# A change to a kernel

A Trainium2 kernel in raw Bass. Each change is traced through the code before it is run; then its result is given, and at the end why.

## The inputs

From the reference program:

~~~python
D_MODEL = 1024
BATCH = 1
SEQ = 512
DEPTH = 1
MIX_WIDTH = D_MODEL
ATTN_WIDTH = D_MODEL // 2
GDN_WIDTH = MIX_WIDTH - ATTN_WIDTH
DIFF_HEAD_DIM = 128
DIFF_QK_DIM = DIFF_HEAD_DIM // 2
DIFF_HEADS = ATTN_WIDTH // DIFF_HEAD_DIM
ATTN_BLOCK = 128
GDN_HEAD_DIM = 128
GDN_HEADS = GDN_WIDTH // GDN_HEAD_DIM
CONV_WIDTH = 4
GDN_CHUNK = 64
IN_COLS = 3 * ATTN_WIDTH + 4 * GDN_WIDTH + 2 * GDN_HEADS
N_KEYS = 128
N_EXPERTS = N_KEYS * N_KEYS
PEER_HEADS = 8
PEER_TOPK = 16
PEER_KEY_DIM = 256
PEER_HALF = PEER_KEY_DIM // 2
PEER_BLOCK = 128
MOD_CHUNKS = 6
NORM_EPS = 1e-6
NEG_INF = -1e30
kernel_name = "hymba_diffattn_gdn_peer_layer"
_drawn_inputs = setup_inputs
def setup_inputs(seed: int = 0) -> dict:
    key = jax.random.key(seed)
    ks = jax.random.split(key, 24)
    D = D_MODEL
    def nrm(k, shape, scale):
        return jax.random.normal(k, shape, jnp.float32) * scale
    dt = jnp.exp(jax.random.uniform(ks[10], (DEPTH, GDN_HEADS), jnp.float32,
                                    minval=math.log(1e-3), maxval=math.log(1e-1)))
    return {
        "x": nrm(ks[0], (BATCH, SEQ, D), 1.0),
        "c": nrm(ks[1], (BATCH, D), 1.0),
        "w_mod": nrm(ks[2], (DEPTH, D, MOD_CHUNKS * D), 0.5 * D ** -0.5),
        "b_mod": nrm(ks[3], (DEPTH, MOD_CHUNKS * D), 0.01),
        "pre_mix_gain": 1.0 + nrm(ks[4], (DEPTH, D), 0.02),
        "post_mix_gain": 1.0 + nrm(ks[5], (DEPTH, D), 0.02),
        "pre_ffn_gain": 1.0 + nrm(ks[6], (DEPTH, D), 0.02),
        "post_ffn_gain": 1.0 + nrm(ks[7], (DEPTH, D), 0.02),
        "w_in": nrm(ks[8], (DEPTH, D, IN_COLS), D ** -0.5),
        "conv_w": nrm(ks[9], (DEPTH, CONV_WIDTH, 3 * GDN_WIDTH), CONV_WIDTH ** -0.5),
        "a_log": jnp.log(jax.random.uniform(ks[11], (DEPTH, GDN_HEADS), jnp.float32,
                                             minval=1.0, maxval=16.0)),
        "dt_bias": dt + jnp.log(-jnp.expm1(-dt)),
        "lambda_q1": nrm(ks[12], (DEPTH, DIFF_QK_DIM), 0.1),
        "lambda_k1": nrm(ks[13], (DEPTH, DIFF_QK_DIM), 0.1),
        "lambda_q2": nrm(ks[14], (DEPTH, DIFF_QK_DIM), 0.1),
        "lambda_k2": nrm(ks[15], (DEPTH, DIFF_QK_DIM), 0.1),
        "attn_norm_gain": 1.0 + nrm(ks[16], (DEPTH, DIFF_HEAD_DIM), 0.02),
        "gdn_norm_gain": 1.0 + nrm(ks[17], (DEPTH, GDN_HEAD_DIM), 0.02),
        "w_out": nrm(ks[18], (DEPTH, MIX_WIDTH, D), MIX_WIDTH ** -0.5),
        "w_query": nrm(ks[19], (DEPTH, D, PEER_HEADS * PEER_KEY_DIM), D ** -0.5),
        "sub_keys": nrm(ks[20], (DEPTH, PEER_HEADS, 2, N_KEYS, PEER_HALF), PEER_HALF ** -0.5),
        "expert_down": nrm(ks[21], (DEPTH, N_EXPERTS, D), D ** -0.5),
        "expert_up": nrm(ks[22], (DEPTH, N_EXPERTS, D), D ** -0.5),
    }
def setup_inputs(seed=0):
    import zlib
    import numpy as np
    out = dict(_drawn_inputs(seed))
    spreads = {}
    factors = {'post_ffn_gain': 8.0, 'lambda_q2': 4.591, 'gdn_norm_gain': 3.018}
    for name, (base, spread) in spreads.items():
        noise = np.random.default_rng([zlib.crc32(name.encode()), seed]).standard_normal(out[name].shape)
        drawn = base * np.exp(spread * noise) if base else spread * noise
        out[name] = __import__('jax').numpy.asarray(drawn.astype(out[name].dtype))
    for name, factor in factors.items():
        out[name] = (out[name] * factor).astype(out[name].dtype)
    return out
~~~

## The kernel

This version passes the check below. Parts that the changes do not touch are left out, as marked.

~~~python
import math
from contextlib import ExitStack
import concourse.bass as bass
from concourse import mybir
F32 = mybir.dt.float32
F32R = mybir.dt.float32r
BF16 = mybir.dt.bfloat16
I32 = mybir.dt.int32
U32 = mybir.dt.uint32
ALU = mybir.AluOpType
ACT = mybir.ActivationFunctionType
AX_X = mybir.AxisListType.X
P = 128
D = 1024
SEQ = 512
KD = D // P
NB = SEQ // P
# ... lines 18 to 25 stand in the diff
LAMBDA_INIT = 0.8 - 0.6 * math.exp(0.0)
PH = 8
TOPK = 16
N_TILES = 128
T_VA, T_Z, T_KQ, T_GDN, T_OUT, T_QUERY = 0, 4, 8, 16, 28, 36
SLOT0 = T_KQ + 2
N_MOD = 48
# ... lines 33 to 42 left out
ROWS = 8
# ... lines 44 to 55 left out
def build(nc, x, c, mod_tiles, mod_bias_col, gain_cols, in_tiles,
# ... lines 57 to 62 left out
    with ExitStack() as ctx:
# ... lines 64 to 74 left out
        ident = at("ident", [P, P], F32)
# ... lines 76 to 94 left out
        kdec = at("kdec", [P, NB, 512], F32)
# ... lines 96 to 99 left out
        onat = at("onat", [P, NB, D], F32, cursor[0] - 4 * D * 4)
# ... lines 101 to 109 left out
        qkvT = at("qkvT", [P, 12, SEQ], F32)
        u = at("u", [P, NB, 512], F32, cursor[0] - 4 * SEQ * 4)
        t_base = cursor[0]
        Tm = at("Tm", [P, NB, 512], F32)
        TT = at("TT", [P, NB, 512], F32)
        PM = at("PM", [P, NB, 512], F32)
# ... lines 116 to 121 left out
        wk = at("wk", [P, 4, 512], F32, t_base + 2 * 512 * 4)
        vbeta = at("vbeta", [P, NB, 512], F32, after_t)
        c_row = at("c_row", [P, D], F32, after_t + D * 4)
        masks = at("masks", [P, 10, P], F32)
        state = at("state", [P, 512], F32)
        vnew = at("vnew", [P, 512], F32)
        ones = at("ones", [P, P], F32, cursor[0] - 512 * 4)
        mrow = at("mrow", [P, 576], F32, cursor[0] + 3 * P * 4)
        gsm = at("gsm", [P, 288], F32)
# ... lines 131 to 137 left out
        LT = at("LT", [P, NB, 512], F32, acts)
        LM = at("LM", [P, NB, 512], F32)
        QKT = at("QKT", [P, NB, 512], F32)
        wT = at("wT", [P, NB, 512], F32)
# ... lines 142 to 144 left out
        M_NOT_STRICT, M_NOT_U, M_U, M_FIRST, MT = 0, 1, 2, 3, 4
        M_STRICT = M_NOT_U
        def mask4(m):
            return masks[:, m, :].unsqueeze(1).to_broadcast([P, H, P])
        def by_head(ap):
            return ap.rearrange("p (h n) -> p h n", h=H)
# ... lines 151 to 159 left out
        rx = small[:, 56:60]
        G_BETA, G_Y, G_AY, G_SP, G_CUM, G_EXP, G_DEC, G_BEXP, G_LOG = range(9)
        QK_STEPS = (4, 5, 6, 7)
        VK_STEPS = (9, 11, 13, 15)
        V_STEPS = (1, 2, 4, 6)
        L2_ORDER = (4, 5, 6, 7, 0, 1, 2, 3)
        ROW_BANK = [0, 2, 3, 1]
        SUM_BANK = [2, 3, 4, 5, 6, 4, 5, 6]
        def g16(i):
            return gsm[:, 16 * i:16 * i + 16]
        g_last = gsm[:, 144:176]
        o_ms = gsm[:, 176:208]
        def heads(g0):
            return o_ms.rearrange("p (b g) -> p b g", b=NB)[:, :, g0:g0 + 4]
        alog4 = gsm[:, 208:212]
        dt4 = gsm[:, 212:216]
        bank = [ctx.enter_context(nc.psum_tensor(f"bank{i}", [P, 512], F32)) for i in range(8)]
        cursor[0] = phase
        S = at("S", [P, NB, 2 * PH, P], F32)
        keys = at("keys", [P, 2 * PH, P], F32)
        qTs = at("qTs", [P, 2, SEQ], F32)
# ... lines 181 to 220 left out
        rows = at("rows", [P, ROWS, D], F32, phase + 32 * 1024)
# ... lines 222 to 285 left out
        s_tc = sem("inv_T_transpose_copied")
        s_tm = sem("inv_T_updated")
        s_tr = sem("inv_T_transposed")
# ... lines 289 to 295 left out
        s_pp = sem("inv_P")
        s_pc = sem("inv_P_copied")
        s_tt = sem("inv_update")
        s_td = sem("inv_T_ready")
# ... lines 300 to 304 left out
        s_osq = sem("gdn_head_squares")
        s_asq = sem("attn_head_squares_then_roots")
        s_ams = sem("attn_mean_squares_then_inverse_roots")
        s_ona = sem("attn_heads_normed")
        s_wS = sem("scan_wS")
        s_vn = sem("scan_vnew")
# ... lines 311 to 313 left out
        s_oc = sem("scan_out_copied")
        s_oms = sem("head_mean_squares")
        s_omr = sem("head_roots")
# ... lines 317 to 482 left out
        def _(pool):
            g = nc.gpsimd
            g.memset(ident[:], 0.0)
# ... lines 486 to 498 left out
            g.affine_select(out=ident[:], in_=ident[:], compare_op=ALU.not_equal, fill=1.0, base=0,
                            pattern=[[-1, P]], channel_multiplier=1).then_inc(s_pool, 1)
            def lo(n, j):
                pool.wait_ge(s_hi, n + 1)
                g.tensor_tensor(wlo[:, j % SPLIT, :], raw[:, j % RAW, :],
                                whi[:, j % SPLIT, :].bitcast(F32), ALU.subtract).then_inc(s_lo, 1)
# ... lines 505 to 508 left out
            def by_head(ap):
                return ap.rearrange("p (h n) -> p h n", h=H)
# ... lines 511 to 514 left out
            for t in range(NB):
                q = qkvT[:, 0:H, t * P:(t + 1) * P]
                last = g.tensor_tensor(q, q, by_head(egT[:, t, :]), ALU.mult)
            last.then_inc(s_qg, 1)
            pool.wait_ge(s_uw, NB)
            for c in range(NCH - 1):
                pool.wait_ge(s_st, c + 1)
# ... lines 522 to 531 stand in the diff
            lows(T_OUT, T_QUERY)
            pool.wait_ge(s_xr, 16 * NB)
            for b in (0, 2):
                pool.wait_ge(s_yg, b // 2 + 1)
                g.tensor_tensor(xn[:, b, :], xn[:, b, :], xs2[:, b, :], ALU.add).then_inc(s_x1[b], 1)
            lows(T_QUERY, T_DOWN)
            for n in range(T_DOWN, T_DOWN + 2):
                pool.wait_ge(s_hi, n + 1)
                g.tensor_tensor(wlo4[:, n % WSLOT, :], raw[:, n % RAW, :],
                                whi4[:, n % WSLOT, :].bitcast(F32), ALU.subtract).then_inc(s_lo, 1)
# ... lines 542 to 564 left out
            def gather_rows(q):
                for k in range(q * APICK, (q + 1) * APICK):
                    if k >= ROWS:
                        pool.wait_ge(s_axpy, k - ROWS + 1)
                    g.indirect_dma_start(
                        out=rows[:, k % ROWS, :], out_offset=None, in_=expert_rows,
# ... lines 571 to 585 left out
        def _(act):
            sc = nc.scalar
            def hi(n):
                raw_wait(act, n)
                if n >= T_DOWN:
                    sc.copy(whi4[:, n % WSLOT, :], raw[:, n % RAW, :]).then_inc(s_hi, 1)
# ... lines 592 to 594 left out
                sc.copy(whi[:, n % SPLIT, :], raw[:, n % RAW, :]).then_inc(s_hi, 1)
# ... lines 596 to 598 left out
            for b in range(NB):
                sc.activation(qkvT[:, 0:2, :], xn[:, b, :].rearrange("p (a n) -> p a n", a=2),
# ... lines 601 to 603 left out
            sc.activation(rstd, rstd, ACT.Sqrt).then_inc(s_rt, 1)
# ... lines 605 to 609 left out
            sc.copy(baw_hi[:], baw[:]).then_inc(s_bas, 1)
            act.wait_ge(s_xij, 1)
            def shifted(half, buf):
                for k in range(KD + 1):
# ... lines 614 to 621 left out
                    if k >= 1:
                        if half == 0:
                            act.wait_ge(s_hf, k)
                        elif k % 2:
# ... lines 626 to 628 left out
                        sc.copy(act_hi[:, k - 1, :], buf[:, (k - 1) % 4, :]).then_inc(s_hhi, 1)
                    if half == 0 and k in (1, 3, 5, 7):
                        hi((k - 1) // 2)
            shifted(0, wk)
# ... lines 633 to 635 left out
            for b in range(NB):
                sc.copy(va[:, b, :], bank[b][:]).then_inc(s_nat, 1)
# ... lines 638 to 654 left out
            sc.activation(g16(G_BETA), g16(G_BETA), ACT.Exp, scale=-1.0)
            sc.activation(g16(G_SP), g16(G_AY), ACT.Exp, scale=-1.0)
            sc.activation(alog4, alog4, ACT.Exp)
            sc.drain()
            sc.activation(g16(G_SP), g16(G_SP), ACT.Ln, bias=1.0).then_inc(s_lame, 1)
# ... lines 660 to 667 left out
            def copy_t(i):
# ... lines 669 to 672 left out
                sc.copy(pT[:, i % 2, 0:n], bank[6][:, 0:n]).then_inc(s_ptc, 1)
            for s in range(T_OUT - SLOT0):
# ... lines 675 to 681 left out
                if s in (10, 14):
                    g = (s - 10) // 4
                    act.wait_ge(s_conv, 4 * g + 4)
                    sc.activation(qkvT[:, 4 * g:4 * g + 4, :], qkvT[:, 4 * g:4 * g + 4, :],
# ... lines 686 to 689 left out
                    for n in range(4 * g, 4 * g + 4):
                        sc.activation(l2r[:, n, :], qkvT[:, n, :], ACT.Square).then_inc(s_sq, 1)
# ... lines 692 to 710 left out
            for t in range(NB):
                sc.activation(QKT[:, t, :], QKT[:, t, :], ACT.Exp)
            sc.activation(g16(G_EXP), g16(G_CUM), ACT.Exp)
            sc.activation(g16(G_DEC), g16(G_DEC), ACT.Exp)
            sc.activation(g_last, g_last, ACT.Exp).then_inc(s_de, 1)
            for t in range(NB):
                act.wait_ge(s_LT, t + 1)
                sc.copy(LT[:, t, :], bank[t][:]).then_inc(s_LTc, 1)
                act.wait_ge(s_t1, t + 1)
                sc.copy(TT[:, t, :], bank[4 + t][:]).then_inc(s_td, 1)
            act.wait_ge(s_conv, 12)
            def silu_v(h):
# ... lines 723 to 741 stand in the diff
                    act.wait_ge(s_qg, 1)
                sc.copy(u[:, t, :], bank[2 * (t % 2)][:])
                sc.copy(wT[:, t, :], bank[2 * (t % 2) + 1][:]).then_inc(s_uwc, 1)
            def gate_copy(g):
                act.wait_ge(s_gsp, g + 1)
                for half in range(2):
                    last = sc.copy((gate_m, gate_f)[g][:, half * 512:(half + 1) * 512],
                                   bank[GATE_BANK[g] + half][:])
                last.then_inc(s_gate, 1)
            def head_squares(b, g0):
                for g in range(g0, g0 + H):
                    last = sc.activation(TT[:, b, (g % H) * HD:(g % H + 1) * HD],
                                         onat[:, b, g * HD:(g + 1) * HD], ACT.Square,
                                         accum_out=o_ms[:, 8 * b + g:8 * b + g + 1])
                return last
            gate_copy(0)
            for b in range(NB):
                last = head_squares(b, 0)
# ... lines 760 to 780 stand in the diff
                act.wait_ge(s_oT, k + 1)
                g = hgain[:, k // 4:k // 4 + 1]
                sc.activation(act_hi[:, k, :], bank[6 + k % 2][:], ACT.Identity, scale=g).then_inc(s_ohi, 1)
            def y_square(b, half):
                return sc.activation(osq[:, (2 * b + half) * 512:(2 * b + half + 1) * 512],
                                     bank[4 * half + b][:], ACT.Square,
                                     accum_out=ssq2[:, 2 * b + half:2 * b + half + 1])
# ... lines 788 to 793 left out
            for b in range(NB + 1):
# ... lines 795 to 800 left out
                if b >= 1:
                    act.wait_ge(s_ym, b)
                    sc.activation(rstd[:, b - 1:b], rstd[:, b - 1:b], ACT.Sqrt).then_inc(s_yr, 1)
# ... lines 804 to 807 left out
            def x1_sqrt(pair):
                act.wait_ge(s_msq, 2 + pair)
                r = rx[:, 2 * pair:2 * pair + 2]
                sc.activation(r, r, ACT.Sqrt).then_inc(s_rt, 1)
# ... lines 812 to 824 left out
            for n in range(16):
# ... lines 826 to 828 left out
                sc.copy(qTs[:, n % 2, :], bank[n % 4][:]).then_inc(s_qT, 1)
                hi(T_QUERY + n + 2)
            def hi_of_down(i, j, t0):
                n = T_DOWN + 3 + t0 + j
                act.wait_ge(s_raw[n % RAW], i * 16 + 16 * (n // RAW + 1))
                sc.copy(whi4[:, n % WSLOT, :], raw[:, n % RAW, :]).then_inc(s_hi, 1)
# ... lines 835 to 860 left out
            def round_coef(t, j):
                act.wait_ge(s_cf, t + 1)
                sc.copy(chi[:, j % WSLOT, :], coef[:, j % WSLOT, :]).then_inc(s_chi, 1)
# ... lines 864 to 868 left out
            def up_ahead(t, i, j, more):
                if more:
# ... lines 871 to 874 left out
                    sc.copy(whi4[:, n % WSLOT, :], raw[:, n % RAW, :]).then_inc(s_hi, 1)
# ... lines 876 to 879 left out
            def out_square(b):
                for half in range(2):
                    w = slice(half * 512, (half + 1) * 512)
# ... lines 883 to 885 left out
            for n in range(NB + 1):
                if n < NB:
# ... lines 888 to 890 left out
                    elif b < NG - 1:
# ... lines 892 to 895 left out
                if n >= 1:
                    b = FINISH[n - 1]
                    act.wait_ge(s_ym, NB + n)
                    sc.activation(rstd[:, b:b + 1], rstd[:, b:b + 1], ACT.Sqrt).then_inc(s_yr, 1)
        @block.tensor
        def _(pe):
            mm = nc.tensor.matmul
            def split_wait(n):
                pe.wait_ge(s_lo, n + 1)
            def column_tile(slot, out_bank, h_low=None, whi=whi, wlo=wlo):
                for k in range(KD):
                    if h_low is not None:
                        pe.wait_ge(s_hlo, h_low + k + 1)
                    w = slice(k * P, (k + 1) * P)
                    mm(out_bank[:], whi[:, slot, w], act_hi[:, k, :], start=(k == 0), stop=False)
                    mm(out_bank[:], whi[:, slot, w], act_lo[:, k, :], start=False, stop=False)
                    last = mm(out_bank[:], wlo[:, slot, w], act_hi[:, k, :], start=False,
                              stop=(k == KD - 1))
                last.then_inc(s_used, 1)
            def natural_tile(slot, q, banks, block_done=None):
                for b in range(NB):
                    for kk in range(2):
                        k = 2 * q + kk
                        w = slice(kk * 512, (kk + 1) * 512)
                        a = slice(b * P, (b + 1) * P)
                        mm(banks[b][:], act_hi[:, k, a], whi[:, slot, w], start=(k == 0), stop=False)
                        mm(banks[b][:], act_hi[:, k, a], wlo[:, slot, w], start=False, stop=False)
                        last = mm(banks[b][:], act_lo[:, k, a], whi[:, slot, w], start=False,
# ... lines 924 to 929 left out
            def x_transposes(k):
                if k >= 2:
                    pe.wait_ge(s_hf, k - 1)
                for b in range(NB):
                    last = nc.tensor.transpose(bank[6 + k % 2][:, b * P:(b + 1) * P],
                                               xn[:, b, k * P:(k + 1) * P], ident[:])
# ... lines 936 to 948 left out
            for k in range(KD):
                mm(bank[2][0:8, :], baw_hi[:, k, :], act_hi[:, k, :], start=(k == 0), stop=False)
                mm(bank[2][0:8, :], baw_hi[:, k, :], act_lo[:, k, :], start=False, stop=False)
                last = mm(bank[2][0:8, :], baw_lo[:, k, :], act_hi[:, k, :], start=False,
# ... lines 953 to 958 left out
            for b in range(NB):
                last = nc.tensor.transpose(bank[3][:, b * 8:b * 8 + 8], baT[:, b * P:(b + 1) * P],
                                           ident[0:8, 0:8])
            last.then_inc(s_ba, 1)
            def scores(i):
# ... lines 964 to 972 left out
                for m in range(2):
                    r = slice(m * QK, (m + 1) * QK)
                    last = mm(bank[2 + 2 * (i % 2) + m][:, 0:(b + 1) * P], qaT[r, h, b * P:(b + 1) * P],
                              kaT[r, h, 0:(b + 1) * P], start=True, stop=True)
                last.then_inc(s_sc, 1)
            def transposes(i):
# ... lines 979 to 981 left out
                for j in range(i % NB + 1):
                    last = nc.tensor.transpose(bank[6][:, j * P:(j + 1) * P],
                                               pr[:, i % 2, 0, j * P:(j + 1) * P], ident[:])
                last.then_inc(s_pt, 1)
            def values(i):
# ... lines 987 to 990 left out
                for j in range(b + 1):
                    last = mm(bank[7][:, 0:HD], pT[:, i % 2, j * P:(j + 1) * P],
                              va[:, j, h * HD:(h + 1) * HD], start=(j == 0), stop=(j == b))
                last.then_inc(s_av, 1)
            def norm_sums(n):
# ... lines 996 to 999 left out
                elif n == 4:
# ... lines 1001 to 1003 left out
                mm(bank[SUM_BANK[n]][:], ones[:], l2r[:, L2_ORDER[n], :], start=True,
# ... lines 1005 to 1022 left out
            def blk(t):
                return slice(t * P, (t + 1) * P)
            def hs(h):
                return slice(h * HD, (h + 1) * HD)
# ... lines 1027 to 1029 left out
            mm(bank[7][:, 0:16], masks[:, M_U, :], g16(G_LOG), start=True, stop=True).then_inc(s_gc, 1)
            for t in range(NB):
                if t == 0:
                    pe.wait_ge(s_conv, 11)
                elif t < 3:
# ... lines 1035 to 1037 left out
                for h in range(H):
                    last = mm(bank[ROW_BANK[t]][:, hs(h)], gB[:, 4 * t + h, :], masks[:, M_U, :],
                              start=True, stop=True)
                last.then_inc(s_row, 1)
                for n in {0: (5, 6), 1: (7,)}.get(t, ()):
# ... lines 1043 to 1045 left out
            for t in range(NB):
                for h in range(H):
                    last = mm(bank[4 + t][:, hs(h)], qkvT[:, 4 + h, blk(t)], qkvT[:, 4 + h, blk(t)],
# ... lines 1049 to 1051 left out
            for t in range(NB):
                pe.wait_ge(s_L, t + 1)
                for h in range(H):
                    last = nc.tensor.transpose(bank[t][:, hs(h)], LM[:, t, hs(h)], ident[:])
                last.then_inc(s_LT, 1)
                pe.wait_ge(s_t0, t + 1)
                for h in range(H):
                    last = nc.tensor.transpose(bank[4 + t][:, hs(h)], Tm[:, t, hs(h)], ident[:])
                last.then_inc(s_t1, 1)
            def qk_products(t):
# ... lines 1062 to 1065 left out
                for h in range(H):
                    last = mm(bank[6 + t % 2][:, hs(h)], qkvT[:, 4 + h, blk(t)], qkvT[:, h, blk(t)],
                              start=True, stop=True)
                last.then_inc(s_kg, 1)
            def vk_transposes(t):
# ... lines 1071 to 1073 left out
                for h in range(H):
                    nc.tensor.transpose(bank[6][:, hs(h)], qkvT[:, 8 + h, blk(t)], ident[:])
                for h in range(H):
                    last = nc.tensor.transpose(bank[7][:, hs(h)], qkvT[:, 4 + h, blk(t)], ident[:])
                last.then_inc(s_vt, 1)
            def level_p(n):
                t = n % NB
                pe.wait_ge(s_lm, n + 1)
                if n < NB:
                    pe.wait_ge(s_td, n + 1)
                else:
                    pe.wait_ge(s_tm, n - NB + 1)
                if n >= 2:
                    pe.wait_ge(s_pc, n - 1)
                for h in range(H):
                    last = mm(bank[t % 2][:, hs(h)], LM[:, t, hs(h)], Tm[:, t, hs(h)], start=True, stop=True)
                last.then_inc(s_pp, 1)
            def level_t(n):
                k, t = divmod(n, NB)
                pe.wait_ge(s_pc, n + 1)
                if n < NB:
                    pe.wait_ge(s_td, n + 1)
                else:
# ... lines 1097 to 1116 stand in the diff
                pe.wait_ge(s_tm, n + 1)
                if n >= 2:
                    pe.wait_ge(s_tc, n - 1)
# ... lines 1120 to 1131 stand in the diff
                if n in VK_STEPS:
                    vk_transposes(VK_STEPS.index(n))
            for t in range(NB):
                pe.wait_ge(s_td, NB + t + 1)
                if t == 0:
                    pe.wait_ge(s_td, 2 * NB)
                    pe.wait_ge(s_vtd, 2 * NB)
                if t >= 2:
                    pe.wait_ge(s_uwc, t - 1)
                for h in range(H):
                    mm(bank[2 * (t % 2)][:, hs(h)], TT[:, t, hs(h)], vbeta[:, t, hs(h)], start=True, stop=True)
                for h in range(H):
                    last = mm(bank[2 * (t % 2) + 1][:, hs(h)], kbeg[:, t, hs(h)], TT[:, t, hs(h)],
                              start=True, stop=True)
                last.then_inc(s_uw, 1)
            def gate_row(g):
                for k in range(KD):
                    last = mm(bank[GATE_BANK[g] + k // 4][:, blk(k % 4)],
                              gcol[:, g, k:k + 1].to_broadcast([P, P]), ident[:], start=True, stop=True)
                last.then_inc(s_gsp, 1)
            pe.wait_ge(s_gcol, 1)
# ... lines 1153 to 1181 stand in the diff
            def head_transposes(k):
                if k == 0:
                    pe.wait_ge(s_ona, NB)
                if k == 4:
                    pe.wait_ge(s_on, NB)
                if k >= 2:
                    pe.wait_ge(s_olo, k - 1)
                for b in range(NB):
                    last = nc.tensor.transpose(bank[6 + k % 2][:, blk(b)], onat[:, b, blk(k)], ident[:])
# ... lines 1191 to 1206 left out
            for k in range(KD):
# ... lines 1208 to 1212 left out
                for b in range(NB):
                    last = nc.tensor.transpose(bank[4 + k % 4][:, blk(b)], xs2[:, b, blk(k)], ident[:])
                last.then_inc(s_xT, 1)
            def key_scores(n):
# ... lines 1217 to 1221 left out
                for b in range(NB):
                    last = mm(bank[4 + n % 2][:, blk(b)], qTs[:, n % 2, blk(b)], keys[:, n, :],
# ... lines 1224 to 1252 left out
            def up_tile(t, j, start, stop):
                pe.wait_ge(s_lo, t + (T_UP + 1))
                pe.wait_ge(s_clo, t + 1)
                for b in range(NG):
                    a = blk(b)
                    if start and b == 2:
                        pe.wait_ge(s_act, N_TILES)
                    for half in range(2):
                        w = slice(half * 512, (half + 1) * 512)
                        o = bank[2 * b + half][:]
                        mm(o, chi[:, j % WSLOT, a], whi4[:, j % WSLOT, w], start=start, stop=False,
                           skip_group_check=True)
                        mm(o, chi[:, j % WSLOT, a], wlo4[:, j % WSLOT, w], start=False, stop=False,
                           skip_group_check=True)
                        last = mm(o, clo[:, j % WSLOT, a], whi4[:, j % WSLOT, w], start=False, stop=stop,
# ... lines 1268 to 1276 left out
            for t in range(N_TILES - 4, N_TILES):
                up_tile(t, t % 4, False, t == N_TILES - 1)
        @block.vector
        def _(dve):
            v = nc.vector
            tt, ts, stt = v.tensor_tensor, v.tensor_scalar, v.scalar_tensor_tensor
            def bc(ap16, t):
# ... lines 1284 to 1302 stand in the diff
            ts(masks[:, M_FIRST, :], xk[:, 0:P], 1, None, ALU.is_equal)
            ts(masks[:, MT:MT + 6, :], xk[:, 0:6 * P].rearrange("p (k n) -> p k n", k=6), 1, None,
               ALU.is_equal)
            v.drain()
            tt(masks[:, MT:MT + 6, :], masks[:, MT:MT + 6, :],
               lt.unsqueeze(1).to_broadcast([P, 6, P]), ALU.mult)
            tt(masks[:, M_FIRST, :], masks[:, M_FIRST, :], masks[:, M_STRICT, :], ALU.mult)
            ts(masks[:, M_NOT_STRICT, :], masks[:, M_STRICT, :], -1.0, NEG, ALU.add, ALU.mult)
            v.drain()
            ts(masks[:, M_NOT_U, :], masks[:, M_U, :], -1.0, -NEG, ALU.add, ALU.mult)
            ts(negm[:], rel[:], 0.0, NEG, ALU.is_lt, ALU.mult).then_inc(s_xij, 1)
# ... lines 1314 to 1321 left out
            def mod_columns(half, k0, k1):
                v.drain()
                w = slice(k0, k1)
# ... lines 1325 to 1334 left out
            def low(half, k, buf):
                dve.wait_ge(s_hhi, KD * half + k + 1)
                tt(act_lo[:, k, :], buf[:, k % 4, :], act_hi[:, k, :].bitcast(F32),
                   ALU.subtract).then_inc(s_hlo, 1)
            dve.wait_ge(s_c, 16 * 3)
            for r in range(4):
                for m in range(4 * r, 4 * r + 4):
                    mod_tile(m)
                    if m == 1:
                        dve.wait_ge(s_ssq, NB)
                        ts(rstd, ssq, 1.0 / D, EPS, ALU.mult, ALU.add).then_inc(s_msq, 1)
# ... lines 1346 to 1349 left out
                if r >= 1:
                    low(0, 2 * r - 2, wk)
                    low(0, 2 * r - 1, wk)
            low(0, KD - 2, wk)
            low(0, KD - 1, wk)
            dve.wait_ge(s_bas, 1)
            tt(baw_lo[:], baw[:], baw_hi[:].bitcast(F32), ALU.subtract).then_inc(s_bas, 1)
# ... lines 1357 to 1359 left out
            def conv(n):
                dve.wait_ge(s_used, T_GDN + n + 1)
                o = qkvT[:, n, :]
                ps = bank[n % 2]
                ts(o, ps[:], conv_w[:, n, 3:4], None, ALU.mult)
# ... lines 1365 to 1376 left out
            ts(hgain[:, 0:1], hgain[:, 0:1], 1.0 - LAMBDA_INIT, None, ALU.mult)
# ... lines 1378 to 1380 left out
            tt(lam[:, 2:3], lam[:, 0:1], lam[:, 1:2], ALU.subtract)
            v.drain()
            ts(lam[:, 2:3], lam[:, 2:3], LAMBDA_INIT, -1.0, ALU.add, ALU.mult)
# ... lines 1384 to 1387 left out
            v.tensor_copy(th(g16(G_BETA)), ba[:, :, 0:4])
            tt(th(g16(G_Y)), ba[:, :, 4:8], dt4.unsqueeze(1).to_broadcast([P, NB, H]), ALU.add)
            v.drain()
            stt(out=g16(G_AY), in0=g16(G_Y), scalar=-1.0, in1=g16(G_Y), op0=ALU.mult,
                op1=ALU.max).then_inc(s_lam, 1)
            dve.wait_ge(s_lame, 2)
            ts(g16(G_BETA), g16(G_BETA), 1.0, None, ALU.add)
            stt(out=g16(G_SP), in0=g16(G_Y), scalar=0.0, in1=g16(G_SP), op0=ALU.max, op1=ALU.add)
            v.drain()
            v.reciprocal(g16(G_BETA), g16(G_BETA))
            stt(out=th(g16(G_LOG)), in0=th(g16(G_SP)), scalar=-1.0,
                in1=alog4.unsqueeze(1).to_broadcast([P, NB, H]), op0=ALU.mult, op1=ALU.mult)
            def biased(i):
# ... lines 1401 to 1414 left out
                ts(asm[:, i % 2, 2:4], asm[:, i % 2, 0:2], -1.0, None, ALU.mult).then_inc(s_mx, 1)
            def difference(i):
# ... lines 1417 to 1422 left out
                ts(pr[:, i % 2, 0, 0:n], pr[:, i % 2, 0, 0:n], a[:, 0:1], None, ALU.mult)
# ... lines 1424 to 1426 left out
            def attn_out(i):
                h, b = divmod(i, NB)
                dve.wait_ge(s_av, i + 1)
                v.tensor_copy(onat[:, b, h * HD:(h + 1) * HD],
                              bank[7][:, 0:HD]).then_inc(s_oa, 1)
            v.drain()
            def decay_spread():
                v.tensor_copy(gB[:], g16(G_LOG).unsqueeze(2).to_broadcast([P, 16, P])).then_inc(s_gB, 1)
# ... lines 1435 to 1448 left out
            v.tensor_copy(g16(G_CUM), bank[7][:, 0:16]).then_inc(s_gcc, 1)
            v.memset(state[:], 0.0).then_inc(s_st, 1)
            v.drain()
            for t in range(NB):
                dve.wait_ge(s_row, t + 1)
                row = by_head(bank[ROW_BANK[t]][:])
                for out, m, ready in ((LM, M_NOT_STRICT, s_du[0]), (QKT, M_NOT_U, s_du[1])):
                    for h in range(H):
                        last = stt(out=out[:, t, h * HD:(h + 1) * HD], in0=row[:, h, :],
# ... lines 1458 to 1469 stand in the diff
                c = L2_ORDER[n]
                stt(out=qkvT[:, c, :], in0=qkvT[:, c, :], scalar=HD ** -0.5 if c < 4 else 1.0,
                    in1=l2r[:, c, :], op0=ALU.mult, op1=ALU.mult).then_inc(s_l2n, 1)
            def first_level(t):
                dve.wait_ge(s_kg, t + 1)
                dve.wait_ge(s_de, t + 1)
                for h in range(H):
                    w = slice(h * HD, (h + 1) * HD)
                    last = stt(out=LM[:, t, w], in0=LM[:, t, w],
                               scalar=g16(G_BETA)[:, 4 * t + h:4 * t + h + 1], in1=bank[4 + t][:, w],
# ... lines 1480 to 1482 left out
                tt(by_head(Tm[:, t, :]), by_head(LM[:, t, :]), mask4(M_FIRST), ALU.mult)
                v.drain()
                tt(by_head(Tm[:, t, :]), ident[:].unsqueeze(1).to_broadcast([P, H, P]),
                   by_head(Tm[:, t, :]), ALU.subtract).then_inc(s_t0, 1)
            def decayed_qk(t):
                if t == 0:
                    dve.wait_ge(s_de, NB + 2)
                    tt(g16(G_BEXP), g16(G_BETA), g16(G_EXP), ALU.mult)
                dve.wait_ge(s_kg, NB + t + 1)
                tt(QKT[:, t, :], QKT[:, t, :], bank[6 + t % 2][:], ALU.mult).then_inc(s_vtd, 1)
            def masked(n):
                k, t = divmod(n, NB)
                if k >= 1:
                    dve.wait_ge(s_pp, n - NB + 1)
                tt(by_head(LM[:, t, :]), by_head(LT[:, t, :]), mask4(MT + 1 + k), ALU.mult).then_inc(s_lm, 1)
# ... lines 1498 to 1509 left out
            def scaled_vk(t):
                dve.wait_ge(s_vt, t + 1)
                tt(by_head(vbeta[:, t, :]), by_head(bank[6][:]), bc(g16(G_BETA), t), ALU.mult)
                tt(by_head(kbeg[:, t, :]), by_head(bank[7][:]), bc(g16(G_BEXP), t), ALU.mult)
                tt(by_head(kdec[:, t, :]), by_head(bank[7][:]), bc(g16(G_DEC), t),
                   ALU.mult).then_inc(s_vtd, 1)
# ... lines 1516 to 1525 stand in the diff
                    decayed_qk(QK_STEPS.index(n))
                if n in VK_STEPS:
                    scaled_vk(VK_STEPS.index(n))
# ... lines 1529 to 1534 stand in the diff
                ts(rows, rows, 1.0 / HD, EPS, ALU.mult, ALU.add).then_inc(s_oms, 1)
            def gated_heads(t):
                dve.wait_ge(s_osq, t + 1)
                o = onat[:, t, 512:1024]
                tt(o, o, zs[:, t, :], ALU.mult)
            def normed_heads(t):
                dve.wait_ge(s_omr, t + 1)
                rows = o_ms[:, 8 * t + 4:8 * t + 8]
                o = onat[:, t, 512:1024]
                v.reciprocal(rows, rows)
                v.drain()
                tt(by_head(o), by_head(o), rows.unsqueeze(2).to_broadcast([P, H, P]),
                   ALU.mult).then_inc(s_on, 1)
            for m in range(24, 26):
# ... lines 1549 to 1574 stand in the diff
            for m in range(26, 30):
                mod_tile(m)
            for k in range(KD):
                dve.wait_ge(s_ohi, k + 1)
                stt(out=act_lo[:, k, :], in0=bank[6 + k % 2][:], scalar=hgain[:, k // 4:k // 4 + 1],
                    in1=act_hi[:, k, :].bitcast(F32), op0=ALU.mult, op1=ALU.subtract).then_inc(s_olo, 1)
            for m in range(30, 40):
                mod_tile(m)
            mod_columns(1, 0, KD)
            def block_mean(b):
# ... lines 1585 to 1587 left out
                ts(rstd[:, b:b + 1], rstd[:, b:b + 1], 1.0 / D, EPS, ALU.mult, ALU.add).then_inc(s_ym, 1)
# ... lines 1589 to 1592 left out
            def y_gated(b):
                for half in range(2):
                    w = slice(half * 512, (half + 1) * 512)
# ... lines 1596 to 1602 left out
            def x1_mean(pair):
                dve.wait_ge(s_ssq, NB + 2 + 2 * pair)
                w = slice(2 * pair, 2 * pair + 2)
                ts(rx[:, w], ssq[:, w], 1.0 / D, EPS, ALU.mult, ALU.add).then_inc(s_msq, 1)
            def x1_root(pair):
                dve.wait_ge(s_rt, 2 + pair)
                w = slice(2 * pair, 2 * pair + 2)
                v.reciprocal(rx[:, w], rx[:, w]).then_inc(s_rx, 1)
            def x1_scaled(b):
                ts(xs2[:, b, :], xn[:, b, :], rx[:, b:b + 1], None, ALU.mult).then_inc(s_xs1, 1)
# ... lines 1613 to 1639 left out
            for k in range(0, KD, 2):
# ... lines 1641 to 1643 left out
                ts(hfl2[:, (k + 1) % 4, :], bank[4 + (k + 1) % 4][:], acol[:, 1, k + 1:k + 2], bcol[:, 1, k + 1:k + 2],
# ... lines 1645 to 1653 left out
            def splits(count):
                for _ in range(count):
                    n = split[0]
                    dve.wait_ge(s_hi, n + 1)
                    tt(wlo4[:, n % WSLOT, :], raw[:, n % RAW, :], whi4[:, n % WSLOT, :].bitcast(F32),
                       ALU.subtract).then_inc(s_lo, 1)
                    split[0] += 1
            def top16(lists, between):
# ... lines 1662 to 1672 left out
                first, second = slice(0, 8), slice(8, 16)
# ... lines 1674 to 1693 left out
            def sparse_picks():
                ts(idx_row[:], esp[:], float(N_TILES * P), None, ALU.add)
                ts(idx_act[:], esp[:], float(SEQ), tokcol[:, NG:NB], ALU.mult, ALU.add)
                v.tensor_copy(gsp[:], pick[:, 2, :]).then_inc(s_idx, 1)
            def merge(b):
                for k in range(0, PICKS, 8):
                    v.max_index(first_u[:, k:k + 8], esp[:, k:k + 8], esp[:])
                ts(cell[:], esp[:], float(TD), tokcol[:, b:b + 1], ALU.mult, ALU.add)
                ts(spare[:], iotaN[:], float(P), tokcol[:, b:b + 1], ALU.mult, ALU.add)
                v.drain()
                v.tensor_copy(first_f[:], first_u[:])
                stt(out=spare[:], in0=spare[:], scalar=float(CELLS + b * P * (PICKS - 1)), in1=cell[:],
                    op0=ALU.add, op1=ALU.subtract)
# ... lines 1707 to 1722 left out
            def retrieve(b):
# ... lines 1724 to 1739 left out
                tt(best[:], best[:], gsum[:, 0:PH].unsqueeze(2).to_broadcast([P, PH, TOPK]),
                   ALU.subtract).then_inc(s_best, 1)
                flat = match[:].rearrange("p h k a -> p (h k) a")
                for m, (op, arg) in enumerate([(ALU.logical_shift_right, 4), (ALU.bitwise_and, 15)]):
                    ts(posi[:], pos[:], arg, None, op)
# ... lines 1745 to 1788 left out
            def clo_of(t):
                dve.wait_ge(s_chi, t + 1)
                tt(clo[:, t % WSLOT, :], coef[:, t % WSLOT, :], chi[:, t % WSLOT, :].bitcast(F32),
                   ALU.subtract).then_inc(s_clo, 1)
            def add_row(k):
                q = k // APICK
                if k % APICK == 0:
                    w = slice(k, k + APICK)
# ... lines 1797 to 1801 left out
                if k == 0:
                    ts(ysp[:], rows[:, 0, :], c, None, ALU.mult).then_inc(s_axpy, 1)
                else:
                    stt(out=ysp[:], in0=rows[:, k % ROWS, :], scalar=c, in1=ysp[:], op0=ALU.mult,
# ... lines 1806 to 1825 left out
            def out_mean(n):
# ... lines 1827 to 1830 left out
                ts(rstd[:, b:b + 1], rstd[:, b:b + 1], 1.0 / D, EPS, ALU.mult, ALU.add).then_inc(s_ym, 1)
            def out_gated(n):
# ... lines 1833 to 1836 left out
                for half in range(2):
                    w = slice(half * 512, (half + 1) * 512)
# ... lines 1839 to 1909 left out
~~~

## The check

Each version is built for the chip and then run in the instruction-level simulator with its race detector on. The run must end, and the outputs must be finite and agree with the reference within bounds. A version can fail by a data race, a semaphore race, a deadlock, NaN or inf, wrong values, a read of memory that it has not written, or a refusal by the build. The simulator fills memory that was never written with NaN and refuses most reads of bytes that still belong to an earlier tile.

## Change 1, to the kernel above

~~~diff
--- before.py
+++ after.py
@@ -18,8 +18,9 @@
 H = 4
 HD = 128
 QK = 64
-CH = 64
+CH = 128
 NCH = SEQ // CH
+CJ = 64
 EPS = 1e-6
 NEG = -1e30
 LOWEST = -3.4e38
@@ -522,10 +523,9 @@
                 g.tensor_tensor(by_head(carried), by_head(state[:]),
                                 g_last[:, 4 * c:4 * c + 4].unsqueeze(2).to_broadcast([P, H, P]),
                                 ALU.mult).then_inc(s_car, 1)
-                if c >= 3:
-                    b = c - 3
-                    if b == 0:
-                        pool.wait_ge(s_ams, 2)
+                if c == 1:
+                    pool.wait_ge(s_ams, 2)
+                for b in {1: (0,), 2: (1, 2, 3)}.get(c, ()):
                     o = by_head(onat[:, b, 0:512])
                     g.tensor_tensor(o, o, o_ms[:, 8 * b:8 * b + 4].unsqueeze(2).to_broadcast([P, H, P]),
                                     ALU.mult).then_inc(s_ona, 1)
@@ -723,19 +723,21 @@
                 last = sc.activation(qkvT[:, 8 + h, :], qkvT[:, 8 + h, :], ACT.Silu)
                 if h == H - 1:
                     last.then_inc(s_silu, 1)
-            for k in range(1, 6):
-                for t in range(NB):
-                    n = (k - 1) * NB + t
-                    act.wait_ge(s_pp, n + 1)
-                    if k > 1:
-                        act.wait_ge(s_tt, n - NB + 1)
+            for n in range(6 * NB):
+                t = n % NB
+                act.wait_ge(s_pp, n + 1)
+                if n >= NB:
+                    act.wait_ge(s_tt, n - NB + 1)
+                if n < 5 * NB:
                     sc.copy(PM[:, t, :], bank[t % 2][:]).then_inc(s_pc, 1)
-                    if n in V_STEPS:
-                        silu_v(V_STEPS.index(n))
-                    if 2 <= n < 4 * NB + 2:
-                        m = n - 2
-                        act.wait_ge(s_tr, m + 1)
-                        sc.copy(TT[:, m % NB, :], bank[4 + m % 2][:]).then_inc(s_tc, 1)
+                else:
+                    sc.copy(PM[CJ:P, t, 0:H * CJ], bank[t % 2][CJ:P, 0:H * CJ]).then_inc(s_pc, 1)
+                if n in V_STEPS:
+                    silu_v(V_STEPS.index(n))
+                if 2 <= n < 5 * NB + 2:
+                    m = n - 2
+                    act.wait_ge(s_tr, m + 1)
+                    sc.copy(TT[:, m % NB, :], bank[4 + m % 2][:]).then_inc(s_tc, 1)
             for t in range(NB):
                 act.wait_ge(s_uw, t + 1)
                 if t == 0:
@@ -760,21 +762,18 @@
             last.then_inc(s_asq, 1)
             sc.drain()
             for c in range(NCH):
-                t = c // 2
-                r = slice(CH * (c % 2), CH * (c % 2) + CH)
                 act.wait_ge(s_qkv, c + 1)
-                sc.copy(onat[r, t, 512:1024], bank[2 + c % 2][r, :]).then_inc(s_oc, 1)
-                if c % 2:
-                    act.wait_ge(s_oc, c + 1)
-                    head_squares(t, H).then_inc(s_osq, 1)
-                if c == 1:
+                sc.copy(onat[:, c, 512:1024], bank[2 + c % 2][:]).then_inc(s_oc, 1)
+                act.wait_ge(s_oc, c + 1)
+                head_squares(c, H).then_inc(s_osq, 1)
+                if c == 0:
                     act.wait_ge(s_ams, 1)
                     sc.activation(heads(0), heads(0), ACT.Sqrt).then_inc(s_asq, 1)
-                if c >= 2 and c % 2 == 0 or c == NCH - 1:
-                    n = t if c == NCH - 1 else t - 1
-                    act.wait_ge(s_oms, n + 1)
-                    rows = o_ms[:, 8 * n + 4:8 * n + 8]
-                    sc.activation(rows, rows, ACT.Sqrt).then_inc(s_omr, 1)
+                for n in (c - 1, c) if c == NCH - 1 else (c - 1,):
+                    if n >= 0:
+                        act.wait_ge(s_oms, n + 1)
+                        rows = o_ms[:, 8 * n + 4:8 * n + 8]
+                        sc.activation(rows, rows, ACT.Sqrt).then_inc(s_omr, 1)
             for k in range(KD):
                 if k in (4, 6):
                     hi(T_OUT + k // 2)
@@ -1097,20 +1096,11 @@
                     pe.wait_ge(s_tc, n - NB + 1)
                 if n == 0:
                     pe.wait_ge(s_LTc, NB)
-                if k < 4:
-                    if n >= 2:
-                        pe.wait_ge(s_tm, n - 1)
-                elif t < 2:
-                    pe.wait_ge(s_tc, n - 1)
-                else:
-                    pe.wait_ge(s_td, NB + t - 1)
+                if n >= 2:
+                    pe.wait_ge(s_tm, n - 1)
                 for h in range(H):
-                    if k < 4:
-                        last = mm(bank[2 + t % 2][:, hs(h)], TT[:, t, hs(h)], PM[:, t, hs(h)],
-                                  start=True, stop=True)
-                    else:
-                        last = mm(bank[4 + t % 2][:, hs(h)], PM[:, t, hs(h)], TT[:, t, hs(h)],
-                                  start=True, stop=True)
+                    last = mm(bank[2 + t % 2][:, hs(h)], TT[:, t, hs(h)], PM[:, t, hs(h)],
+                              start=True, stop=True)
                 last.then_inc(s_tt, 1)
             def t_transposes(n):
                 t = n % NB
@@ -1120,12 +1110,35 @@
                 for h in range(H):
                     last = nc.tensor.transpose(bank[4 + t % 2][:, hs(h)], Tm[:, t, hs(h)], ident[:])
                 last.then_inc(s_tr, 1)
-            for n in range(5 * NB + 1):
+            def join_p(t):
+                n = 5 * NB + t
+                pe.wait_ge(s_tm, 4 * NB + t + 1)
+                pe.wait_ge(s_pc, n - 1)
+                for h in range(H):
+                    last = mm(bank[t % 2][CJ:P, h * CJ:(h + 1) * CJ], LT[:, t, h * HD + CJ:(h + 1) * HD],
+                              Tm[:, t, h * HD:h * HD + CJ], start=True, stop=True)
+                last.then_inc(s_pp, 1)
+            def join_t(t):
+                pe.wait_ge(s_pc, 5 * NB + t + 1)
+                pe.wait_ge(s_tc, 4 * NB + t + 1)
+                if t < 2:
+                    pe.wait_ge(s_tm, 5 * NB + t - 1)
+                else:
+                    pe.wait_ge(s_td, NB + t - 1)
+                for h in range(H):
+                    last = mm(bank[2 + t % 2][0:CJ, h * CJ:(h + 1) * CJ], PM[CJ:P, t, h * CJ:(h + 1) * CJ],
+                              TT[CJ:P, t, h * HD + CJ:(h + 1) * HD], start=True, stop=True)
+                last.then_inc(s_tt, 1)
+            for n in range(6 * NB + 1):
                 if n < 5 * NB:
                     level_p(n)
-                if n >= 1:
+                elif n < 6 * NB:
+                    join_p(n - 5 * NB)
+                if 1 <= n <= 5 * NB:
                     level_t(n - 1)
-                if 2 <= n < 4 * NB + 2:
+                elif n > 5 * NB:
+                    join_t(n - 5 * NB - 1)
+                if 2 <= n < 5 * NB + 2:
                     t_transposes(n - 2)
                 if n in QK_STEPS:
                     qk_products(QK_STEPS.index(n))
@@ -1153,29 +1166,24 @@
             gate_row(0)
             pe.wait_ge(s_uwc, NB)
             for c in range(NCH):
-                t = c // 2
-                r = slice(CH * (c % 2), CH * (c % 2) + CH)
-                tok = slice(c * CH, (c + 1) * CH)
                 pe.wait_ge(s_st, c + 1)
                 for h in range(H):
-                    off = h * HD + CH * (c % 2)
-                    last = mm(bank[0][r, hs(h)], wT[:, t, off:off + CH], state[:, hs(h)], start=True, stop=True)
+                    last = mm(bank[0][:, hs(h)], wT[:, c, hs(h)], state[:, hs(h)], start=True, stop=True)
                 last.then_inc(s_wS, 1)
                 if c == 0:
                     pe.wait_ge(s_qg, 1)
                 if c >= 2:
                     pe.wait_ge(s_oc, c - 1)
                 for h in range(H):
-                    mm(bank[2 + c % 2][r, hs(h)], qkvT[:, h, tok], state[:, hs(h)], start=(h == 0),
+                    mm(bank[2 + c % 2][:, hs(h)], qkvT[:, h, blk(c)], state[:, hs(h)], start=(h == 0),
                        stop=False, skip_group_check=True)
                 pe.wait_ge(s_vn, c + 1)
                 if c < NCH - 1:
                     for h in range(H):
-                        last = mm(bank[1][:, hs(h)], kdec[r, t, hs(h)], vnew[r, hs(h)], start=True, stop=True)
+                        last = mm(bank[1][:, hs(h)], kdec[:, c, hs(h)], vnew[:, hs(h)], start=True, stop=True)
                     last.then_inc(s_kv, 1)
                 for h in range(H):
-                    off = h * HD + CH * (c % 2)
-                    last = mm(bank[2 + c % 2][r, hs(h)], QKT[r, t, off:off + CH], vnew[r, hs(h)],
+                    last = mm(bank[2 + c % 2][:, hs(h)], QKT[:, c, hs(h)], vnew[:, hs(h)],
                               start=False, stop=True, skip_group_check=True)
                 last.then_inc(s_qkv, 1)
             pe.wait_ge(s_gate, 1)
@@ -1284,19 +1292,13 @@
                 return ap16[:, 4 * t:4 * t + 4].unsqueeze(2).to_broadcast([P, H, P])
             dve.wait_ge(s_pool, 1)
             lt = wk[:, 0, P:2 * P]
-            same = wk[:, 0, 2 * P:3 * P]
             xo = wk[:, 1, 0:P].bitcast(I32)
             xk = wk[:, 2:4, :].rearrange("p a n -> p (a n)").bitcast(I32)
             tt(lt, xij[:, 0, :], xij[:, 1, :], ALU.is_lt)
             tt(masks[:, M_STRICT, :], xij[:, 0, :], xij[:, 1, :], ALU.is_gt)
             tt(xo, xij[:, 0, :], xij[:, 1, :], ALU.bitwise_xor)
             v.drain()
-            ts(same, xo, CH, None, ALU.is_lt)
-            v.drain()
-            tt(masks[:, M_U, :], lt, same, ALU.mult)
-            tt(masks[:, M_STRICT, :], masks[:, M_STRICT, :], same, ALU.mult)
-            v.drain()
-            tt(masks[:, M_U, :], masks[:, M_U, :], ident[:], ALU.add)
+            tt(masks[:, M_U, :], lt, ident[:], ALU.add)
             for k in range(6):
                 ts(xk[:, k * P:(k + 1) * P], xo, k, None, ALU.logical_shift_right)
             v.drain()
@@ -1458,12 +1460,9 @@
                                    scalar=g16(G_CUM)[:, 4 * t + h:4 * t + h + 1], in1=masks[:, m, :],
                                    op0=ALU.subtract, op1=ALU.add)
                     last.then_inc(ready, 1)
-                for s in range(2):
-                    r = slice(CH * s, CH * (s + 1))
-                    tt(g16(G_DEC)[r, 4 * t:4 * t + 4], row[r, :, CH * s + CH - 1],
-                       g16(G_CUM)[r, 4 * t:4 * t + 4], ALU.subtract)
-                    c = 2 * t + s
-                    last = v.tensor_copy(g_last[:, 4 * c:4 * c + 4], row[:, :, CH * s + CH - 1])
+                tt(g16(G_DEC)[:, 4 * t:4 * t + 4], row[:, :, CH - 1], g16(G_CUM)[:, 4 * t:4 * t + 4],
+                   ALU.subtract)
+                last = v.tensor_copy(g_last[:, 4 * t:4 * t + 4], row[:, :, CH - 1])
             last.then_inc(s_du[1], 1)
             def qk_normed(n):
                 dve.wait_ge(s_l2e, n + 1)
@@ -1516,10 +1515,12 @@
             def updated(n):
                 k, t = divmod(n, NB)
                 dve.wait_ge(s_tt, n + 1)
-                if k < 4:
-                    tt(Tm[:, t, :], Tm[:, t, :], bank[2 + t % 2][:], ALU.subtract).then_inc(s_tm, 1)
-                else:
-                    tt(TT[:, t, :], TT[:, t, :], bank[4 + t % 2][:], ALU.subtract).then_inc(s_td, 1)
+                tt(Tm[:, t, :], Tm[:, t, :], bank[2 + t % 2][:], ALU.subtract).then_inc(s_tm, 1)
+            def joined(t):
+                dve.wait_ge(s_tt, 5 * NB + t + 1)
+                ts(by_head(TT[0:CJ, t, :])[:, :, CJ:HD],
+                   bank[2 + t % 2][0:CJ, 0:H * CJ].rearrange("p (h n) -> p h n", h=H), -1.0, None,
+                   ALU.mult).then_inc(s_td, 1)
             for n in range(5 * NB):
                 updated(n)
                 if n in QK_STEPS:
@@ -1529,6 +1530,8 @@
                 if n + NB < 5 * NB:
                     v.drain()
                     masked(n + NB)
+            for t in range(NB):
+                joined(t)
             def mean_squares(t):
                 dve.wait_ge(s_osq, t + 1)
                 rows = o_ms[:, 8 * t + 4:8 * t + 8]
@@ -1549,26 +1552,25 @@
                 mod_tile(m)
             dve.wait_ge(s_uwc, NB)
             for c in range(NCH):
-                t = c // 2
-                r = slice(CH * (c % 2), CH * (c % 2) + CH)
                 dve.wait_ge(s_wS, c + 1)
-                tt(vnew[r, :], u[r, t, :], bank[0][r, :], ALU.subtract).then_inc(s_vn, 1)
-                if c == 1:
+                tt(vnew[:], u[:, c, :], bank[0][:], ALU.subtract).then_inc(s_vn, 1)
+                if c == 0:
                     dve.wait_ge(s_asq, 1)
                     ts(heads(0), heads(0), 1.0 / HD, EPS, ALU.mult, ALU.add).then_inc(s_ams, 1)
-                if c == 2:
+                if c == 1:
                     dve.wait_ge(s_asq, 2)
                     v.reciprocal(heads(0), heads(0)).then_inc(s_ams, 1)
-                if c >= 2 and c % 2 == 0:
-                    mean_squares(t - 1)
+                if c >= 1:
+                    mean_squares(c - 1)
                 if c < NCH - 1:
                     dve.wait_ge(s_car, c + 1)
                     dve.wait_ge(s_kv, c + 1)
                     tt(state[:], carried, bank[1][:], ALU.add).then_inc(s_st, 1)
-                if c >= 2 and c % 2 == 0:
-                    gated_heads(t - 1)
-                if c >= 3 and c % 2 == 1:
-                    normed_heads(t - 1)
+                if c >= 1:
+                    gated_heads(c - 1)
+                if c >= 2:
+                    normed_heads(c - 2)
+            normed_heads(NB - 2)
             mean_squares(NB - 1)
             gated_heads(NB - 1)
             normed_heads(NB - 1)
~~~

### Trace

1. The diff in order.
 - Constants: `CH` 64→128, so `NCH` = 512/128 = 4; new `CJ` = 64.
 - Pool: the `s_ona` work moves to c = 1 (block 0) and c = 2 (blocks 1, 2, 3).
 - ACT inverse loop: 24 trips; trips 20–23 copy PM[64:128, t, 0:256]; TT copies run to m = 19.
 - ACT scan: whole-block copies into `onat`, squares and roots per block.
 - PE: `level_t` loses its k = 4 branch; `join_p` (banks 0/1) and `join_t` (banks 2/3) are new.
 - PE scan: full 128-row operands.
 - DVE masks: `same` is gone.
 - DVE spread: `G_DEC` and `g_last` are written once per t.
 - DVE: `updated` always writes Tm; `joined` writes TT[0:64, t, 64:128 of each head].
 - DVE scan: four trips, reordered norms.

2. Masks. M_U = lt + ident is the full 128-token triangle. `masks` slots MT+1..MT+5 select xor values 2–3 up to 32–63, and M_FIRST selects 1. Values 64–127 belong to the join. Every xor distance is covered once. A `v.drain()` stands between the writes of `lt`, `xo` and their readers. Nothing is lost with `same`.

3. Is the join algebra right? LT[j,i] = L[i,j]. `join_p` forms L[64:, :] times Tm[:, 0:64]. Tm is still block diagonal there, so P = L21·T11, on partitions 64–127. `join_t` takes PM[64:128] as lhsT and TT[64:128, 64:128] as rhs, giving (T22·P)ᵀ on partitions 0–63. `joined` negates it into TT[0:64, 64:128], which is T21ᵀ. Correct.

4. Operand legality. Both `join_t` operands start at partition 64; its output starts at 0. `join_p` has full K and output start 64. The Trainium skill's TensorE page permits starts at 0/32/64/96. The PSUM page's row-tile warning concerns two row tiles writing one bank × quadrant: banks 2/3 were drained before `join_t` (next step), and `join_p` writes banks 0/1, so the two never share a bank.

5. Inverse semaphores, first trips. `level_t(0)` and `level_t(1)` skip the `s_tm` wait; `level_t(2)` waits `s_tm` ≥ 1, the drain of bank 2. A middle trip, n = 10: `level_p` waits s_lm 11, s_tm 7, s_pc 9; all come from earlier steps.
 - Step 20: `join_p(0)` waits s_tm 17 and s_pc 19. Bank 0's last user was 18, whose copy is the 19th increment. Then `level_t(19)` and `t_transposes(18)`.
 - Step 21: `join_t(0)` waits s_pc 21, s_tc 17, s_tm 19. ACT trip 20 needs s_pp 21 and s_tt 17, both issued already. Bank 2 was drained by updated(18), which is s_tm 19.
 - Step 22: `join_t(1)` waits s_tm 20, updated(19) of bank 3.
 - Step 23: `join_t(2)` waits s_td 5, which is joined(0), reached after s_tt 21.
 - Step 24: `join_t(3)` waits s_pc 24, s_tc 20, s_td 6.
 ACT's last TT copy is m = 19 in trip 21, with s_tr 20 from step 21. No cycle appears.

6. PM and TT hazards. ACT trip 20 overwrites part of PM[:,0] after s_tt 17, when `level_t(16)` has finished reading. `joined(t)` writes TT rows 0–63 while `join_t` reads rows 64–127. The product `TT[:, t, hs(h)]` for u waits `s_td` 2·NB = 8. Banks 0/1 are free by s_pc 24, banks 2/3 by s_td 8. LT is now read until `join_p(3)`; its printed overlay begins at `acts`, and the printed `act_hi` writes from the head transposes come after the scan. The overlays in lines left out cannot be checked.

7. Scan. Trip 0: s_st 1, wS into bank 0, vnew on s_wS 1, kv and qkv on s_vn 1. Does the full-width `vnew[:]` write in trip 1 race with trip 0's qkv reading it? s_wS 2 is raised by a matmul after those in PE order, and the TensorE page says matmuls complete in program order. Bank 2 is reused at c = 2 after `s_oc` 1. State is rewritten after s_kv. These close.

8. Norm handshake. DVE c = 0 waits s_asq 1, raises s_ams 1; ACT c = 0 takes the root, s_asq 2; DVE c = 1 raises s_ams 2; Pool then norms block 0 after issuing car 2, the very value DVE waits for next. `s_ona` totals 1 + 3 = 4. At the tail, DVE c = 3 runs mean_squares(2), gated(2), normed(1) on s_omr 2 (ACT c = 2), then normed(2) on s_omr 3, which ACT c = 3 raises after s_oms 3; then mean_squares(3), s_oms 4, s_omr 4. No deadlock. `normed_heads` has its own drain before reading gated data.

9. `g_last`. The declaration is unchanged: `g_last = gsm[:, 144:176]`, 32 columns, sized for eight chunks of four heads. The old writer ran c = 2t + s from 0 to 7, filling 0–31. The new writer is `v.tensor_copy(g_last[:, 4 * t:4 * t + 4], row[:, :, CH - 1])` for t = 0..3: columns 0–3, 4–7, 8–11, 12–15. Columns 16–31, which are gsm[:, 160:176], lose their writer.
 Does anything read them? ACT still executes `sc.activation(g_last, g_last, ACT.Exp).then_inc(s_de, 1)` over all 32 columns. That line is outside the diff.

10. Could another printed name have written gsm[:, 160:176] earlier? `g16(i)` reaches at most i = 8, columns 128–143. `o_ms` starts at 176; `alog4` and `dt4` at 208 and 212. For overlays: `ones` at cursor − 512·4 followed by `mrow` at cursor + 3·P·4 returns to the end of `vnew`, provided an explicit offset moves the cursor, as LT followed by LM suggests. `mrow` then takes 576 floats and `gsm` follows it, outside mrow. No printed memset covers gsm. A write in left-out lines cannot be excluded, but the passing code needed none, since all 32 columns had a writer. The later-phase buffers are written afterwards.

11. Consequence. Pool reads g_last[:, 4c:4c+4] for c = 0..2 only, so the stale columns reach no output. The fault is the Exp itself: it reads 16 columns per partition that hold the simulator's NaN fill. That happens before the inverse levels, on every schedule.

12. Weighing. The join, the scan and the handshakes close on their waits. The one fault is the full-width Exp of a half-written `g_last`, certain on the printed lines and met before the changed inverse loop. The forecast is a failure by reading memory never written; a report as NaN on the way is the nearest alternative, and a pass would need an unseen initialisation of gsm.

Verdict before the run: it reads memory that it has not written, or goes out of bounds (chance of passing: 9 in 100).

### Result

The version read memory that it had not written, or went out of bounds.

~~~text
RuntimeError: Attempt to read data for sbuf tensor gsm_95 (id: 52) accessed memory that's partially uninitialized
~~~

## Trying a fix

Steps 9 and 11 found this: the partially uninitialized `gsm` of the message holds `gsm[:, 160:176]`, read by the full-width `Exp` of `g_last`. Four chunks need sixteen columns, so the view must shrink to them; narrowing the declaration mends every whole-view use at once.

~~~diff
--- before.py
+++ after.py
@@ -169,5 +169,5 @@
         def g16(i):
             return gsm[:, 16 * i:16 * i + 16]
-        g_last = gsm[:, 144:176]
+        g_last = gsm[:, 144:160]
         o_ms = gsm[:, 176:208]
         def heads(g0):
~~~

The four writes fill columns 144 to 159 exactly, so `Exp` reads only written values, and Pool's slices for c = 0 to 2 stay inside the view. No space, count or semaphore changes. The remaining risk is a fault that the early stop hid in the new join, the whole-block scan or an overlay in lines left out; the printed waits and algebra close, so a pass is more likely. Chance of passing: 84 in 100.

The patched version passed the check.

The pass confirms that the narrowed view ends the refused read, and that the join, the scan and the handshakes, which the early stop had hidden, hold in the simulator; the patched version was not run on a chip. The patch cures the fault: `Exp` now touches written columns alone. It adds no order and gives up nothing of the change. Columns 160 to 175 of `gsm` stay allocated and unused, and no other printed place needs mending.

## Why change 1 failed

The rule that decides the case is the check's own: a version can fail by a read of memory that it has not written, whether or not the result is used. Before the change, eight groups of four columns filled the whole view, so the full-width `Exp` had a writer for every column.

On a chip (not run) the Exp works element by element with no accumulator here, and Pool reads only `g_last[:, 4 * c:4 * c + 4]` for c = 0..2, so the stale columns reach no output: only the checker objects.

The trace in hindsight. Step 9 decided it, by comparing the declared width of the view with the columns now written and then looking outside the diff for a reader. Step 11 rightly kept the fault out of the results. Step 10 had to leave open an earlier write in left-out lines; the message settles that no write covered the whole of what was read. The patched version differs from the failing one only in this view and passed, so the overlays that step 6 could not see did no harm in the simulator.

To carry over. When a change writes less of a scratch view than before, compare the view's declared width with the columns now written, and look for any operation, in the diff or outside it, that still reads the rest.
